# A change to a kernel

A Trainium2 kernel in Tile. Each change is traced through the code before it is run; then its result is given, and at the end why.

## The inputs

From the reference program:

~~~python
D_MODEL = 1024
BATCH = 1
SEQ = 512
DEPTH = 2
CHUNK = 64
N_EVEN = (DEPTH + 1) // 2
N_ODD = DEPTH // 2
EPS = 1e-6
LN_EPS = 1e-5
ROPE_THETA = 10000.0
CONV_DIM = D_MODEL
CONV_WIDTH = 31
RWKV_HEAD = 64
RWKV_HEADS = D_MODEL // RWKV_HEAD
RWKV_DIM = RWKV_HEADS * RWKV_HEAD
LORA_DIM = 64
GN_EPS = 64e-5
ATT_HEADS = 16
ATT_HEAD_DIM = 128
ATT_DIM = ATT_HEADS * ATT_HEAD_DIM
IDX_HEADS = 8
IDX_HEAD_DIM = 64
TOPK_MAX = 256
Q_BLOCK = 128
EVEN_SIZES = (CONV_DIM, CONV_DIM, CONV_DIM,
              RWKV_DIM, RWKV_DIM, RWKV_DIM,
              LORA_DIM, LORA_DIM, RWKV_DIM)
EVEN_COLS = sum(EVEN_SIZES)
EVEN_OUT = CONV_DIM + RWKV_DIM
ODD_SIZES = (ATT_DIM, ATT_HEAD_DIM, ATT_HEAD_DIM,
             IDX_HEADS * IDX_HEAD_DIM, IDX_HEAD_DIM, IDX_HEADS,
             ATT_DIM)
ODD_COLS = sum(ODD_SIZES)
N_MIXERS = 2
N_LRU_LAYERS = (DEPTH + 1) // 2
N_FOX_LAYERS = DEPTH // 2
LRU_WIDTH = 1536
LRU_BLOCKS = 12
LRU_BLOCK_W = LRU_WIDTH // LRU_BLOCKS
CONV_WIDTH_2 = 4
def setup_inputs(seed=0):
    out = dict(first_inputs(seed))
    for name, value in second_inputs(seed + 1).items():
        if name != "x":
            out[name + "_2"] = value
    return out
def setup_inputs(seed=0):
    import zlib
    import numpy as np
    out = dict(_drawn_inputs(seed))
    spreads = {}
    factors = {'rwkv_mu_lora': 3.111, 'rwkv_w_up': 4.76, 'lru_ba_2': 35.212, 'lru_bx_2': 8.0}
    for name, (base, spread) in spreads.items():
        noise = np.random.default_rng([zlib.crc32(name.encode()), seed]).standard_normal(out[name].shape)
        drawn = base * np.exp(spread * noise) if base else spread * noise
        out[name] = __import__('jax').numpy.asarray(drawn.astype(out[name].dtype))
    for name, factor in factors.items():
        out[name] = (out[name] * factor).astype(out[name].dtype)
    return out
~~~

## The kernel

This version passes the check below. Parts that the changes do not touch are left out, as marked.

~~~python
import contextlib
import math
from contextlib import ExitStack
import concourse.bass as bass
import concourse.tile as tile
from concourse import mybir
from concourse._compat import with_exitstack
F = mybir.dt.float32
R = mybir.dt.float32r
B16 = mybir.dt.bfloat16
I32 = mybir.dt.int32
AF = mybir.ActivationFunctionType
OP = mybir.AluOpType
AX = mybir.AxisListType.X
PSUM = bass.MemoryType.PSUM
P = 128
S = 512
D = 1024
ND = D // P
NT = S // P
EPS = 1e-6
LN_EPS = 1e-5
GN_EPS = 64e-5
E05 = math.exp(-0.5)
C = 64
NCH = S // C
# ... lines 27 to 39 left out
def cols(t, n=ND):
    return [t[:, i:i + 1] for i in range(n)]
class Ctx:
    def __init__(self, ctx, tc):
# ... lines 44 to 47 left out
        self.wp = en(tc.tile_pool(name="wp", bufs=1))
        self.keep = en(tc.tile_pool(name="keep", bufs=1))
        self.dram = en(tc.tile_pool(name="dram", bufs=1, space=bass.MemoryType.DRAM))
        self.sb = self.psp = None
        self.slots, self.pslots = {}, {}
        self.ahead = {}
        self.cb = {}
    def name(self, s):
        self.n += 1
        return f"{s}{self.n}"
    @contextlib.contextmanager
    def layer(self, name, ps, **slots):
        self.slots, self.pslots = slots, ps
        with self.tc.tile_pool(name=name, bufs=1) as self.sb:
            with self.tc.tile_pool(name=name + "p", bufs=1, space=PSUM) as self.psp:
                yield
    def t(self, tag="s", shape=(P, S), dt=F, bufs=None):
        n = self.name(tag)
        pool = self.keep if tag in KEEP else self.sb
        return pool.tile(list(shape), dt, name=n, tag=tag, bufs=bufs or KEEP.get(tag) or self.slots[tag])
    def one(self, name, shape, dt=F):
        return self.sb.tile(list(shape), dt, name=self.name(name))
    def ps(self, tag="mm"):
        return self.psp.tile([P, S], F, name=self.name("ps"), tag=tag, bufs=self.pslots[tag])
    def load_consts(self, ins):
        nc, cp = self.nc, self.const
        self.ins = ins
        self.vec = cp.tile([P, NVEC], F, name="vec")
        nc.sync.dma_start(out=self.vec, in_=ins["vec"])
        self.ident = cp.tile([P, P], F, name="ident")
        nc.sync.dma_start(out=self.ident, in_=ins["ident"])
        self.ones = cp.tile([P, P], F, name="ones")
        nc.vector.memset(self.ones, 1.0)
    def load(self, name, shape):
        t = self.one(name, shape)
        self.nc.sync.dma_start(out=t, in_=self.ins[name])
        return t
    def bias(self, v):
        if v not in self.cb:
            t = self.const.tile([P, 1], F, name=self.name("cb"))
            self.nc.vector.memset(t, float(v))
            self.cb[v] = t
        return self.cb[v]
# ... lines 91 to 100 stand in the diff
        if got:
            return got
        nc = self.nc
        raw = self.wp.tile([P, 8, P], F, name=self.name("wr"), tag="wr", bufs=3)
        nc.sync.dma_start(out=raw[:, :kn], in_=self.ins[key][idx][:, k0:k0 + kn])
        h = self.wp.tile([P, 8, P], R, name=self.name("wh"), tag="wh", bufs=2)
        l = self.wp.tile([P, 8, P], R, name=self.name("wl"), tag="wl", bufs=2)
        nc.scalar.copy(h[:, :kn], raw[:, :kn])
        nc.gpsimd.tensor_tensor(out=l[:, :kn], in0=raw[:, :kn], in1=h[:, :kn].bitcast(F), op=OP.subtract)
        return h, l
    def prefetch(self, key, idx, k0=0, kn=8):
        self.ahead[key, idx, k0] = self.wsplit(key, idx, k0, kn)
    def mm3(self, ps, w, x, first=True, last=True):
# ... lines 114 to 120 stand in the diff
        while i < len(ct):
            g = ct[i:i + group]
            group = 1
            i += len(g)
            pss = [self.ps() for _ in g]
            for k0 in range(0, KT, 8):
                kn = min(8, KT - k0)
                w = [self.wsplit(key, (*sub, c), k0, kn) for c in g]
                for k in range(kn):
                    for p, (h, l) in zip(pss, w):
                        self.mm3(p, (h[:, k], l[:, k]), xs[k0 + k], k0 + k == 0, k0 + k == KT - 1)
            for c, p in zip(g, pss):
# ... lines 133 to 139 stand in the diff
                    sl = slice(t * P, (t + 1) * P)
                    for k in range(2):
                        x = [z[:, sl] for z in xs[2 * k2 + k]]
                        self.mm3(pss[t], x, [z[:, k] for z in w], k2 + k == 0, 2 * k2 + k == len(xs) - 1)
            for t in range(NT):
                evac(g, t, pss[t])
    def split(self, src, tag, scale=None):
        nc = self.nc
        h, l = self.t(tag, dt=R), self.t(tag, dt=R)
        self.split_to(src, h, l, scale)
        return h, l
    def split_to(self, src, h, l, scale=None):
        nc = self.nc
        if scale is None:
            nc.scalar.copy(h, src)
            nc.vector.tensor_tensor(out=l, in0=src, in1=h.bitcast(F), op=OP.subtract)
        else:
            nc.scalar.mul(h, src, scale)
            nc.vector.scalar_tensor_tensor(out=l, in0=src, scalar=scale, in1=h.bitcast(F), op0=OP.mult, op1=OP.subtract)
    def bcast_tok(self, r, tag):
        d = self.t("dg", (P, NT, P), bufs=1)
        self.nc.vector.tensor_tensor(out=d, in0=self.ident.unsqueeze(1).to_broadcast([P, NT, P]), in1=r.unsqueeze(2).to_broadcast([P, NT, P]), op=OP.mult)
        p = self.ps(tag)
        self.nc.tensor.matmul(p, lhsT=self.ones, rhs=d.rearrange("p a b -> p (a b)"), start=True, stop=True)
        return p
    def col(self, n=NT):
        return self.t("col", (P, n), bufs=8)
    def normed(self, xT, r, g, shift=None):
        out = []
# ... lines 169 to 182 stand in the diff
    def add(self, x):
        K, nc = self.K, self.K.nc
        sq = K.t(self.tags[0] if self.i in (0, ND - 1) else self.tags[1])
        nc.scalar.activation(sq, x, AF.Square, scale=1.0 if self.g is None else self.g[self.i])
        if self.i == 0:
            self.acc = sq
        elif self.i == ND - 1:
            self.last = sq
# ... lines 191 to 193 left out
    def finish(self, tag):
        K, mm = self.K, self.K.nc.tensor.matmul
        p = K.ps(tag)
        for t in range(NT):
            sl = slice(t * P, (t + 1) * P)
            mm(p[:, t:t + 1], lhsT=self.acc[:, sl], rhs=K.ones[:, 0:1], start=True, stop=False)
            mm(p[:, t:t + 1], lhsT=self.last[:, sl], rhs=K.ones[:, 0:1], start=False, stop=True)
        return p[:, :NT]
def rms_cols(K, s):
    r = K.col()
    K.nc.scalar.activation(r, s, AF.Sqrt, scale=1.0 / D, bias=K.bias(EPS))
# ... lines 205 to 209 left out
    nc.scalar.activation(t, t, AF.Exp, scale=-1.0)
# ... lines 211 to 220 left out
class Ada:
    def __init__(self, K, l):
        self.K, self.l = K, l
# ... lines 224 to 230 stand in the diff
            c = K.cs[:, k:k + 1]
            for o in range(0, w, S):
                s = slice(o, o + S)
                if k == 0:
# ... lines 235 to 249 stand in the diff
    mm = nc.tensor.matmul
    W = "even_w_in"
    VAL, GLU, AG, CR, CKK, CVV, CWA, BG = 0, 8, 16, 24, 32, 40, 48, 49
    v3 = lambda z: z.rearrange("p (c t) -> p c t", t=C)
    p4 = lambda z: z[:, :256].rearrange("p (c t) -> p c t", t=C)
    hs = lambda b: slice(64 * b, 64 * b + 64)
    K.cs = K.const.tile([P, ND], F, name="cs")
# ... lines 257 to 265 stand in the diff
            xT.append(x)
# ... lines 267 to 277 stand in the diff
        up = K.load("rwkv_up", (P, D))
        tiny = K.one("tiny", (P, 72))
        ommu, ka2, ka3, wa2, cb2 = tiny[:, 0:25], tiny[:, 25:33], tiny[:, 33:41], tiny[:, 41:57], tiny[:, 57:65]
# ... lines 281 to 301 left out
        def head_sums(sqs, f):
# ... lines 303 to 309 left out
            for t in range(NT):
                nc.tensor.transpose(p[:8, t * P:(t + 1) * P], r[:, 8 * t:8 * t + 8], K.ident)
            o = K.t("hs", (8, S), bufs=1)
            nc.scalar.copy(o, p[:8])
            return o
        def head_bcast(r8, j):
            p = K.ps("t")
            mm(p, lhsT=ind8[:, j * P:(j + 1) * P], rhs=r8, start=True, stop=True)
            return p
# ... lines 319 to 325 stand in the diff
                    kT[ft] = K.t("k")
                    lerp(p, K.v("rwkv_mu_rkv", 8 + ft), ommu[:, 8 + ft:9 + ft], kT[ft])
                K.project(W, [CKK + f for f in self.fts], hT, ev_k)
                sqs = []
                for ft in self.fts:
                    sq = K.t()
                    nc.scalar.activation(sq, kT[ft], AF.Square, scale=K.v("rwkv_vec", 16 + ft))
                    sqs.append(sq)
# ... lines 334 to 341 left out
                for j, ft in enumerate(self.fts):
                    st = {}
# ... lines 344 to 353 left out
                    L = K.t()
# ... lines 355 to 362 left out
                    kk = L
# ... lines 364 to 367 left out
                    nc.scalar.activation(ak, a, AF.Identity, scale=ka2[:, ft:ft + 1], bias=ka3[:, ft:ft + 1])
                    nc.vector.tensor_tensor(out=ak, in0=kT[ft], in1=ak, op=OP.mult)
                    nc.vector.scalar_tensor_tensor(out=kk, in0=a, scalar=1.0, in1=kk, op0=OP.add, op1=OP.mult)
                    for b in range(2):
                        nc.vector.scalar_tensor_tensor(out=BK[hs(b), j, :, b], in0=v3(kk)[hs(b)], scalar=0.5, in1=v3(iP)[hs(b)], op0=OP.mult, op1=OP.mult)
                        nc.gpsimd.tensor_tensor(out=BK[hs(b), j, :, 1 - b], in0=v3(ak)[hs(b)], in1=v3(iP)[hs(b)], op=OP.mult)
                    nc.vector.scalar_tensor_tensor(out=ak, in0=st["r"], scalar=K.v("rwkv_r_k", ft), in1=ak, op0=OP.mult, op1=OP.mult)
                    p = K.ps("t")
# ... lines 376 to 384 stand in the diff
                        for b in range(2):
# ... lines 386 to 404 stand in the diff
                nc.vector.tensor_copy(Yu[:, 0:1, 1:2], Nu[:, 0:1, 1:2])
                for t in range(2, 32):
# ... lines 407 to 437 stand in the diff
                for b in range(2):
                    p = K.ps("t")
                    for j in range(4):
                        mm(p[:, j * P:(j + 1) * P], lhsT=BK[hs(b), j, c].rearrange("p a t -> p (a t)"), rhs=AR[hs(b), j, c], start=True, stop=True)
                    nc.vector.tensor_tensor(out=G[:, :, b], in0=p.rearrange("p (u t) -> p u t", t=P), in1=gmask.unsqueeze(1).to_broadcast([P, 4, P]), op=OP.mult)
                p = K.ps("t")
                for j in range(4):
                    nc.tensor.transpose(p[:, j * P:(j + 1) * P], BK[:, j, c].rearrange("p a t -> p (a t)"), K.ident)
                BKt = K.t("BKt", (P, 8, C))
                nc.scalar.copy(BKt, v3(p))
                SAV = K.t("SAV", (P, 2, 4, C))
# ... lines 449 to 455 left out
                for j in range(4):
                    for b in range(2):
                        mm(pu[hs(b), j * C:(j + 1) * C], lhsT=G[hs(1 - b), j, b, 0:C], rhs=SAV[hs(1 - b), b, j], start=True, stop=True)
                U = K.t("U", (P, 4, C))
                nc.scalar.copy(U, p4(pu))
                if ST is not None:
                    pu = K.ps("u")
                    for j in range(4):
                        for b in range(2):
                            mm(pu[hs(b), j * C:(j + 1) * C], lhsT=AR[hs(b), j, c, 0], rhs=ST[hs(b), j], start=True, stop=True)
                    nc.vector.tensor_tensor(out=U, in0=p4(pu), in1=U, op=OP.add)
# ... lines 467 to 473 stand in the diff
                    pc = K.ps("u")
                    for j in range(4):
                        for b in range(2):
                            mm(pc[hs(b), j * C:(j + 1) * C], lhsT=BKt[:, 2 * j + b], rhs=SAV[:, b, j], start=True, stop=True)
                    new = K.t("ST", (P, 4, C))
                    pcb = self.PC[:, :, c].unsqueeze(2).to_broadcast([P, 4, C])
                    if ST is None:
                        nc.vector.tensor_tensor(out=new, in0=p4(pc), in1=pcb, op=OP.mult)
                    else:
                        nc.vector.tensor_tensor(out=new, in0=p4(pc), in1=ST, op=OP.add)
                        nc.vector.tensor_tensor(out=new, in0=new, in1=pcb, op=OP.mult)
                    self.ST = new
                py = K.ps("u")
                for j in range(4):
                    for b in range(2):
# ... lines 489 to 496 stand in the diff
                    p = K.ps("t")
                    mm(p, lhsT=bcenter, rhs=self.AR[:, j, :, 0], start=True, stop=True)
                    y, sq = K.t("k"), K.t()
                    nc.scalar.copy(y, p)
                    nc.scalar.activation(sq, p, AF.Square)
                    yc.append(y)
                    sqs.append(sq)
                def f_gn(r, p):
                    nc.scalar.activation(r, p, AF.Sqrt, scale=1.0 / 64, bias=K.bias(GN_EPS))
                    nc.vector.reciprocal(r, r)
                r8 = head_sums(sqs, f_gn)
                out = []
                for j, ft in enumerate(self.fts):
# ... lines 510 to 522 stand in the diff
            st = {}
            def ev_g(c, p):
                st["g"] = K.t("fg")
                nc.scalar.activation(st["g"], p, AF.Tanh, scale=0.5)
            def ev_v(c, p):
# ... lines 528 to 589 stand in the diff
            x = K.t("x")
# ... lines 591 to 597 stand in the diff
            y = K.t()
            nc.sync.dma_start(out=y, in_=d)
            ys.append(K.split(y, "h"))
        ss = SumSq(K, tags=("k", "v"))
        def ev_o2(c, p):
            ev_o(c, p)
            ss.add(xT[c])
# ... lines 605 to 644 left out
def rope(K, p, cos, sin, half, rows=P):
    nc = K.nc
    s, t = K.t(), K.t()
    for i in range(0, rows, half):
        j = i ^ half
        nc.scalar.copy(s[i:i + half], p[j:j + half])
    nc.vector.tensor_tensor(out=t[:rows], in0=p[:rows], in1=cos[:rows], op=OP.mult)
    nc.gpsimd.tensor_tensor(out=s[:rows], in0=s[:rows], in1=sin[:rows], op=OP.mult)
    nc.vector.tensor_tensor(out=t[:rows], in0=t[:rows], in1=s[:rows], op=OP.add)
    return t
def dsa_layer(K, xT, rcol, tabs, A):
    nc = K.nc
    mm = nc.tensor.matmul
    H = 16
# ... lines 659 to 665 stand in the diff
    ki, qi = {}, []
    def ev_ki(c, p):
        t = rope(K, p, cosI, sinI, 32, 64)
        h, l = ki["x"] = K.t("ki", dt=R), K.t("ki", dt=R)
        K.split_to(t[:64], h[:64], l[:64])
# ... lines 671 to 673 left out
        nc.scalar.mul(ws[64:72], p[64:72], 8 ** -0.5)
        pt = K.ps("t")
        for t in range(NT):
            nc.tensor.transpose(pt[:, 8 * t:8 * t + 8], ws[64:72, t * P:(t + 1) * P], K.ident[64:72, 64:72])
# ... lines 678 to 684 stand in the diff
    nc.vector.tensor_copy(ci, pf)
    nc.vector.tensor_single_scalar(ci, ci, 6, op=OP.arith_shift_right)
    cid = pf
    nc.vector.tensor_copy(cid, ci)
    pt = K.ps("t")
    for t in range(NT):
        nc.tensor.transpose(pt[:, t * P:(t + 1) * P], cid[:, t * P:(t + 1) * P], K.ident)
    cq = K.one("cq", (P, NT))
    nc.vector.tensor_copy(cq, pt[:, 0:S:P])
    bias = []
    def select(t):
        qs = slice(t * P, t * P + P)
        adm, acc = K.t("adm"), K.t("acc")
        nc.vector.tensor_scalar(out=adm, in0=cid, scalar1=cq[:, t:t + 1], scalar2=None, op0=OP.is_le)
        nc.vector.tensor_scalar(out=acc, in0=adm, scalar1=1.0, scalar2=-NEG, op0=OP.subtract, op1=OP.mult)
        for h in range(8):
            r = slice(64 * (h % 2), 64 * (h % 2) + 64)
            p = K.ps("lg")
            K.mm3(p, [z[r, qs] for z in qi[h // 2]], [z[r] for z in ki["x"]])
            rl = K.t("rl")
# ... lines 705 to 717 left out
    def ev_v(c, p):
        f = K.t()
        nc.scalar.copy(f, p)
        pt = K.ps("t")
# ... lines 722 to 730 left out
    K.project(W, [CK], hT, ev_k)
    K.project(W, [CV], hT, ev_v)
    K.project(W, [0, 1], hT, ev_q)
    for t in range(1, NT):
        select(t)
        K.project(W, list(range(2 + 5 * (t - 1), min(H, 2 + 5 * t))), hT, ev_q)
    vh, vl = kv["v"]
    SC = 128 ** -0.5
# ... lines 739 to 747 stand in the diff
            mx, sm = K.t("st", (P, 1)), K.t("st", (P, 1))
            nc.vector.tensor_tensor_reduce(out=pp, in0=lg, in1=bias[t], scale=1.0, scalar=-3e38, op0=OP.add, op1=OP.max, accum_out=mx)
# ... lines 750 to 765 stand in the diff
            nc.vector.scalar_tensor_tensor(out=g, in0=g, scalar=1.0, in1=p, op0=OP.add, op1=OP.mult)
# ... lines 767 to 776 stand in the diff
    r1 = rms_cols(K, s1.finish("t"))
    m = K.col()
    nc.vector.tensor_tensor(out=m, in0=s2.finish("t"), in1=r1, op=OP.mult)
    nc.vector.tensor_tensor(out=m, in0=m, in1=r1, op=OP.mult)
    rr = K.const.tile([P, 2, NT], F, name="rr")
# ... lines 782 to 784 left out
def lru_layer(K, xT, rr):
    nc = K.nc
    NB = 12
    rp = K.bcast_tok(rr[:, 0], "t")
    for i, x in enumerate(xT):
        nc.vector.scalar_tensor_tensor(out=x, in0=x, scalar=K.v("final_g", i), in1=rp, op0=OP.mult, op1=OP.mult)
    rp = K.bcast_tok(rr[:, 1], "t")
    hT = K.normed(xT, rp, [K.v("norm_g_2", i) for i in range(ND)])
# ... lines 793 to 798 left out
    sp, sn = t[4], t[5]
# ... lines 800 to 804 left out
    ys = []
    for n0 in range(0, NB, 4):
        blk = []
        for n in range(n0, n0 + 4):
# ... lines 809 to 818 left out
            xs = K.split(xc, "xs")
# ... lines 820 to 838 left out
            def ev_g(c, p):
                g = K.t("g")
                blk.append((n, r, i, m, u, g))
                st = nc.scalar.activation(g, p, AF.Tanh, scale=0.5)
# ... lines 843 to 860 left out
def fox_layer(K, xT, rcol, out):
    nc = K.nc
    mm = nc.tensor.matmul
    rp = K.bcast_tok(rcol, "t")
    hT = K.normed(xT, rp, [K.v("norm_g_2", ND + i) for i in range(ND)])
# ... lines 866 to 871 left out
    V = [tuple(K.t("V", (P, D), R) for _ in range(2)) for _ in range(NT)]
# ... lines 873 to 891 left out
    pt = K.ps("t")
# ... lines 893 to 900 left out
    ys = []
    for pr in range(8):
        st = {}
        def ev(c, p):
            st["q" if c < 8 else "k"] = K.split(p, "qk", 0.125 if c < 8 else 1.0)
        K.project("fox_w_qkg", [pr, 8 + pr], hT, ev)
        po = [K.ps("po") for _ in range(2)]
        for b in range(2):
            hd = 2 * pr + b
# ... lines 910 to 917 stand in the diff
                lg = K.ps("lg")
                K.mm3(lg[:, :nn], [z[r, qs] for z in st["q"]], [z[r, :nn] for z in st["k"]], True, False)
                mm(lg[:, qs], lhsT=identb, rhs=maskb, start=False, stop=True)
                pp = K.t("pp")
                mx, sm = K.t("st", (P, 1)), K.t("st", (P, 1))
                nc.vector.tensor_tensor_reduce(out=pp[:, :n], in0=lg[:, :n], in1=nb[:, :n], scale=1.0, scalar=-3e38, op0=OP.add, op1=OP.max, accum_out=mx)
# ... lines 924 to 940 stand in the diff
            nc.vector.scalar_tensor_tensor(out=g, in0=g, scalar=1.0, in1=p, op0=OP.add, op1=OP.mult)
            for b in range(2):
                r = slice(64 * b, 64 * b + 64)
                nc.vector.tensor_tensor(out=g[r], in0=po[b][r], in1=g[r], op=OP.mult)
            ys.append(g)
        K.project("fox_w_qkg", [16 + pr], hT, ev_g)
    gb = K.one("gb", (P, D))
    nc.sync.dma_start(out=gb, in_=K.ins["final_g_2"].to_broadcast([P, D]))
# ... lines 949 to 958 left out
    def ev_o(g, t, p):
        xs = xtok[t][:, g * S:(g + 1) * S]
        nc.vector.tensor_tensor(out=xs, in0=xs, in1=p, op=OP.add)
        sq = K.t("s")
        nc.scalar.activation(sq, xs, AF.Square, accum_out=ss[:, t, g:g + 1])
        if g == 1:
# ... lines 965 to 968 left out
            for q in range(2):
                c = slice(q * S, q * S + S)
                nc.vector.scalar_tensor_tensor(out=xtok[t][:, c], in0=xtok[t][:, c], scalar=r, in1=gb[:, c], op0=OP.mult, op1=OP.mult)
            nc.sync.dma_start(out=out[t * P:(t + 1) * P], in_=xtok[t])
    K.project_tok("fox_w_out", [K.split(y, "h", 0.5) for y in ys], ev_o)
@with_exitstack
def tile_blocks(ctx, tc, ins, out):
    K = Ctx(ctx, tc)
# ... lines 977 to 987 stand in the diff
    return w.reshape(k // P, P, n // P, P).transpose(2, 1, 0, 3)
def _wm(w):
    return w.reshape(4, 2, P, 2, S).transpose(3, 0, 2, 1, 4).reshape(2, 4, P, 8, P)
# ... lines 991 to 1032 left out
def kernel(**inputs):
# ... lines 1034 to 1037 left out
    ins = {k[3:]: nc.dram_tensor(k, v.shape, mybir.dt.from_np(v.dtype), kind="ExternalInput").ap() for k, v in arrays.items()}
# ... lines 1039 to 1043 left out
~~~

## The check

Each version is built for the chip and then run in the instruction-level simulator with its race detector on. The run must end, and the outputs must be finite and agree with the reference within bounds. A version can fail by a data race, a semaphore race, a deadlock, NaN or inf, wrong values, a read of memory that it has not written, or a refusal by the build. The simulator fills memory that was never written with NaN and refuses most reads of bytes that still belong to an earlier tile. Tile gives a tile its slot at its first write; tiles of one tag take their slots in the order in which the code first writes them, while other ready work may be reordered; a deadlock over slots is found when the kernel is built.

## Change 1, to the kernel above

~~~diff
--- before.py
+++ after.py
@@ -91,10 +91,10 @@
     def v(self, name, i=0, n=1):
         o = VCOL[name] + i
         return self.vec[:, o:o + n]
-    def spill(self, t):
+    def spill(self, t, eng=None):
         n = self.name("sp")
         d = self.dram.tile(list(t.shape), F, name=n, tag=n)
-        self.nc.sync.dma_start(out=d, in_=t)
+        (eng or self.nc.sync).dma_start(out=d, in_=t)
         return d
     def wsplit(self, key, idx, k0, kn):
         got = self.ahead.pop((key, idx, k0), None)
@@ -114,7 +114,7 @@
         mm = self.nc.tensor.matmul
         mm(ps, lhsT=w[0], rhs=x[0], start=first, stop=False)
         mm(ps, lhsT=w[0], rhs=x[1], start=False, stop=False)
-        mm(ps, lhsT=w[1], rhs=x[0], start=False, stop=last)
+        self.last_mm = mm(ps, lhsT=w[1], rhs=x[0], start=False, stop=last).ins
     def project(self, key, ct, xs, evac, group=1, sub=()):
         KT = len(xs)
         i = 0
@@ -133,7 +133,7 @@
                 evac(c, p)
     def project_tok(self, key, xs, evac):
         for g in range(2):
-            pss = [self.ps() for _ in range(NT)]
+            pss = [self.ps(tag) for tag in ("mm", "mm", "lg", "lg")]
             for k2 in range(len(xs) // 2):
                 w = [z.rearrange("p (k a) c -> p k (a c)", k=2) for z in self.wsplit(key, (g, k2), 0, 8)]
                 for t in range(NT):
@@ -169,14 +169,13 @@
         for i, x in enumerate(xT):
             f = self.t("f")
             self.nc.vector.scalar_tensor_tensor(out=f, in0=x, scalar=g[i], in1=r, op0=OP.mult, op1=OP.mult)
-            if shift is None:
-                out.append(self.split(f, "h"))
-            else:
-                h, l = self.t("h", dt=R), self.t("h", dt=R)
-                self.nc.scalar.activation(h, f, AF.Identity, bias=shift[i])
-                self.nc.vector.scalar_tensor_tensor(out=l, in0=f, scalar=shift[i], in1=h.bitcast(F), op0=OP.add, op1=OP.subtract)
-                out.append((h, l))
+            out.append(self.split(f, "h") if shift is None else self.shifted(f, shift[i]))
         return out
+    def shifted(self, f, shift):
+        h, l = self.t("h", dt=R), self.t("h", dt=R)
+        self.nc.scalar.activation(h, f, AF.Identity, bias=shift)
+        self.nc.vector.scalar_tensor_tensor(out=l, in0=f, scalar=shift, in1=h.bitcast(F), op0=OP.add, op1=OP.subtract)
+        return h, l
 class SumSq:
     def __init__(self, K, g=None, tags=("sqa", "sq")):
         self.K, self.g, self.tags, self.i = K, g, tags, 0
@@ -224,7 +223,7 @@
         self.m = K.const.tile([P, 24], F, name=K.name("mod"))
     def part(self, j, n, tag, pstag):
         K, nc, w = self.K, self.K.nc, n * P
-        acc = K.t(tag + "a", (P, w))
+        acc = K.t("awa", (P, w))
         for k in range(ND):
             raw = K.t(tag, (P, w))
             nc.sync.dma_start(out=raw, in_=K.ins["ada_w"][self.l, k * P:(k + 1) * P, j * P:j * P + w])
@@ -235,15 +234,16 @@
                     nc.vector.tensor_scalar(out=acc[:, s], in0=raw[:, s], scalar1=c, scalar2=None, op0=OP.mult)
                 else:
                     nc.vector.scalar_tensor_tensor(out=acc[:, s], in0=raw[:, s], scalar=c, in1=acc[:, s], op0=OP.mult, op1=OP.add)
-        p = K.ps(pstag)
-        for i in range(n):
-            nc.tensor.matmul(p[:, i:i + 1], lhsT=acc[:, i * P:(i + 1) * P], rhs=K.ones[:, 0:1], start=True, stop=True)
-        nc.vector.tensor_tensor(out=self.m[:, j:j + n], in0=p[:, :n], in1=K.v("ada_b", 24 * self.l + j, n), op=OP.add)
-    def done(self):
+        def rest():
+            p = K.ps(pstag)
+            for i in range(n):
+                nc.tensor.matmul(p[:, i:i + 1], lhsT=acc[:, i * P:(i + 1) * P], rhs=K.ones[:, 0:1], start=True, stop=True)
+            nc.vector.tensor_tensor(out=self.m[:, j:j + n], in0=p[:, :n], in1=K.v("ada_b", 24 * self.l + j, n), op=OP.add)
+        return rest
+    def scale(self):
         K = self.K
         self.g1 = K.const.tile([P, ND], F, name=K.name("g1"))
         K.nc.vector.scalar_tensor_tensor(out=self.g1, in0=self.m[:, 8:16], scalar=1.0, in1=K.v("norm_g", ND * self.l, ND), op0=OP.add, op1=OP.mult)
-        self.shift, self.gate = self.m[:, 0:8], self.m[:, 16:24]
 def even_layer(K, ada1):
     nc = K.nc
     ins = K.ins
@@ -257,9 +257,9 @@
     nc.scalar.activation(K.cs, K.v("c", 0, ND), AF.Silu)
     A = Ada(K, 0)
     xT = []
-    with K.layer("ada0", {"u": 2, "t": 2}, aw=6, awa=2, f=2, sqa=2, sq=2, xs=8):
+    with K.layer("ada0", {"u": 2, "t": 2}, aw=6, awa=2, f=8, sqa=2, sq=2, xs=8):
         ss = SumSq(K)
-        A.part(8, 8, "aw", "u")
+        A.part(8, 8, "aw", "u")()
         for i in range(ND):
             x = K.t("xs")
             nc.sync.dma_start(out=x, in_=ins["xT"][:, i])
@@ -267,11 +267,17 @@
             ss.add(x)
         for c in (CWA, CKK):
             K.prefetch(W, (c,))
-        A.part(0, 8, "aw", "u")
-        A.done()
+        A.scale()
         rp = K.bcast_tok(rms_cols(K, ss.finish("t")), "t")
-        hT = K.normed(xT, rp, cols(A.g1), cols(A.shift))
-    with K.layer("even", {"mm": 3, "t": 3, "u": 2}, s=6, k=4, v=4, q4=3, no=1, Yt=4, BKt=2, SAV=2, U=2, ST=2, cu=2, fg=2, aw=2, awa=1):
+        fs = []
+        for i, x in enumerate(xT):
+            f = K.t("f")
+            nc.vector.scalar_tensor_tensor(out=f, in0=x, scalar=A.g1[:, i:i + 1], in1=rp, op0=OP.mult, op1=OP.mult)
+            fs.append(f)
+        for j in (0, 4):
+            A.part(j, 4, "aw", "u")()
+        hT = [K.shifted(f, A.m[:, i:i + 1]) for i, f in enumerate(fs)]
+    with K.layer("even", {"mm": 3, "t": 3, "u": 2}, s=6, k=4, v=4, q4=3, no=1, Yt=1, BKt=2, SAV=2, U=2, ST=2, cu=2, fg=2, mean=2, awa=1):
         ka = K.v("rwkv_vec", 24, 8)
         bones, bcenter, gmask = K.load("bones", (P, P)), K.load("bcenter", (P, P)), K.load("gmask", (P, P))
         cmask, ind2, ind8 = K.load("cmask", (P, S)), K.load("ind2", (P, 2)), K.load("ind8", (8, 4 * P))
@@ -319,7 +325,7 @@
         class Half:
             def __init__(self, hf):
                 self.hf, self.fts = hf, range(4 * hf, 4 * hf + 4)
-            def prep(self):
+            def prep(self, between):
                 kT, self.vT, self.bon = {}, {}, {}
                 def ev_k(c, p):
                     ft = c - CKK
@@ -376,9 +382,12 @@
                     mm(p, lhsT=bones, rhs=ak, start=True, stop=True)
                     nc.vector.tensor_tensor(out=a, in0=p, in1=self.vT[j], op=OP.mult)
                     self.bon[j] = K.spill(a)
+                    between(j)
             def inverse(self):
                 AR, BK = self.AR, self.BK
-                Nt, Yt, X11 = {}, {}, {}
+                No, Nu = K.t("no", (P, 4 * NCH, 32)), K.t("q4", (P, 32, 32))
+                n = K.name("sp")
+                nd = K.dram.tile([P, 4 * NCH, C], F, name=n, tag=n)
                 for j in range(4):
                     p = K.ps("t")
                     for c in range(NCH):
@@ -386,19 +395,12 @@
                             mm(p[hs(b), c * C:(c + 1) * C], lhsT=BK[hs(b), j, c, b], rhs=AR[hs(b), j, c, 0], start=True, stop=True)
                     n = K.t(shape=(P, NCH, C))
                     nc.vector.tensor_tensor(out=n, in0=v3(p), in1=gmask[:, None, 0:C].to_broadcast([P, NCH, C]), op=OP.mult)
-                    nd = K.spill(n)
-                    if j == 0:
-                        No = K.t("no", (P, 4, NCH, 32))
-                        Nu = K.t("q4", (P, 32, 32))
-                    Nt[j] = No[:, j]
-                    for b in range(2):
-                        r = 64 * b
-                        nc.sync.dma_start(out=No[r:r + 32, j], in_=nd[r:r + 32, :, 32:64])
-                    for b in range(2):
-                        for q in range(2):
-                            o = 64 * q + 16 * j + 8 * b
-                            r = 64 * b + 32 * q
-                            nc.sync.dma_start(out=Nu[o:o + 8], in_=nd[r:r + 32, :, 32 * q:32 * q + 32].rearrange("a c b -> c a b"))
+                    nc.sync.dma_start(out=nd[:, NCH * j:NCH * j + NCH], in_=n)
+                quarters = [(b, q, 64 * b + 32 * q, slice(64 * q + 32 * b, 64 * q + 32 * b + 32)) for b in range(2) for q in range(2)]
+                for b, q, r, o in quarters:
+                    nc.sync.dma_start(out=Nu[o], in_=nd[r:r + 32, :, 32 * q:32 * q + 32].rearrange("a u b -> u a b"))
+                    if q == 0:
+                        nc.sync.dma_start(out=No[r:r + 32], in_=nd[r:r + 32, :, 32:64])
                 Yu, pr = K.t("q4", (P, 32, 32)), K.t("q4", (P, 32, 32))
                 nc.gpsimd.memset(Yu, 0.0)
                 nc.gpsimd.memset(Yu.rearrange("p a b -> p (a b)")[:, 0::33], 1.0)
@@ -407,31 +409,30 @@
                     nb = Nu[:, 0:t, t].unsqueeze(1).to_broadcast([P, t, t])
                     nc.vector.tensor_tensor(out=pr[:, 0:t, 0:t], in0=Yu[:, 0:t, 0:t], in1=nb, op=OP.mult)
                     nc.vector.tensor_reduce(out=Yu[:, 0:t, t], in_=pr[:, 0:t, 0:t], op=OP.add, axis=AX)
-                nc.vector.tensor_copy(pr[0:64], Yu[0:64].rearrange("p a b -> p b a"))
-                Yd, Xd = K.spill(Yu), K.spill(pr[0:64])
-                x4 = K.t("q4", (P, 4, NCH, 32))
-                for j in range(4):
-                    y, x = K.t("Yt", (P, NCH, C)), x4[:, j]
-                    Yt[j], X11[j] = y, x
-                    for b in range(2):
-                        r = 64 * b
-                        o = 16 * j + 8 * b
-                        nc.gpsimd.memset(y[r + 32:r + 64, :, 0:32], 0.0)
-                        nc.sync.dma_start(out=y[r:r + 32, :, 0:32], in_=Yd[o:o + 8].rearrange("c a b -> a c b"))
-                        nc.sync.dma_start(out=y[r + 32:r + 64, :, 32:64], in_=Yd[64 + o:64 + o + 8].rearrange("c a b -> a c b"))
-                        nc.sync.dma_start(out=x[r:r + 32], in_=Xd[o:o + 8].rearrange("c a b -> a c b"))
+                Yd = K.spill(Yu)
+                self.last = nc.vector.tensor_copy(pr[0:64], Yu[0:64].rearrange("p a b -> p b a"))
+                Xd = K.spill(pr[0:64])
+                Yt = self.Yt = K.t("Yt", (P, 4 * NCH, C))
+                X11 = K.t("q4", (P, 4 * NCH, 32))
+                for b, q, r, o in quarters:
+                    f = lambda d, o: d[o].rearrange("u a b -> a u b")
+                    nc.sync.dma_start(out=Yt[r:r + 32, :, 32 * q:32 * q + 32], in_=f(Yd, o))
+                    if q == 0:
+                        nc.sync.dma_start(out=X11[r:r + 32], in_=f(Xd, o))
+                    else:
+                        nc.gpsimd.memset(Yt[r:r + 32, :, 0:32], 0.0)
                 for j in range(4):
                     p, p2 = K.ps("t"), K.ps("t")
                     o1 = K.t("o1", (P, NCH, 32), bufs=1)
                     for b in range(2):
                         r, r2 = slice(64 * b, 64 * b + 32), slice(64 * b + 32, 64 * b + 64)
                         for c in range(NCH):
-                            mm(p[r2, 32 * c:32 * c + 32], lhsT=Nt[j][r, c], rhs=X11[j][r, c], start=True, stop=True)
+                            mm(p[r2, 32 * c:32 * c + 32], lhsT=No[r, NCH * j + c], rhs=X11[r, NCH * j + c], start=True, stop=True)
                         nc.scalar.copy(o1[r2], p[r2, :256].rearrange("p (c t) -> p c t", t=32))
                         for c in range(NCH):
-                            mm(p2[r, 32 * c:32 * c + 32], lhsT=o1[r2, c], rhs=Yt[j][r2, c, 32:64], start=True, stop=True)
-                        nc.scalar.copy(Yt[j][r, :, 32:64], p2[r, :256].rearrange("p (c t) -> p c t", t=32))
-                self.Yt, self.ST = Yt, None
+                            mm(p2[r, 32 * c:32 * c + 32], lhsT=o1[r2, c], rhs=Yt[r2, NCH * j + c, 32:64], start=True, stop=True)
+                        nc.scalar.copy(Yt[r, NCH * j:NCH * j + NCH, 32:64], p2[r, :256].rearrange("p (c t) -> p c t", t=32))
+                self.ST = None
             def chunk(self, c):
                 AR, BK, ST = self.AR, self.BK, self.ST
                 G = K.t("q4", (P, 4, 2, P))
@@ -467,7 +468,7 @@
                 ps = K.ps("u")
                 for j in range(4):
                     for b in range(2):
-                        mm(ps[hs(b), j * C:(j + 1) * C], lhsT=self.Yt[j][hs(b), c], rhs=U[hs(b), j], start=True, stop=True)
+                        mm(ps[hs(b), j * C:(j + 1) * C], lhsT=self.Yt[hs(b), NCH * j + c], rhs=U[hs(b), j], start=True, stop=True)
                 nc.scalar.copy(SAV[0:64, 0], p4(ps)[0:64])
                 nc.vector.tensor_copy(SAV[64:128, 1], p4(ps)[64:128])
                 if c < NCH - 1:
@@ -489,8 +490,9 @@
                         o = py[hs(b), j * C:(j + 1) * C]
                         if ST is not None:
                             mm(o, lhsT=ST[hs(b), j], rhs=AR[hs(b), j, c, 1], start=True, stop=False)
-                        mm(o, lhsT=SAV[:, b, j], rhs=G[:, j, b, C:], start=ST is None, stop=True)
+                        last = mm(o, lhsT=SAV[:, b, j], rhs=G[:, j, b, C:], start=ST is None, stop=True)
                 nc.scalar.copy(AR[:, :, c, 0], p4(py))
+                return last.ins
             def finish(self, gate):
                 sqs, yc = [], []
                 for j in range(4):
@@ -510,13 +512,13 @@
                     p = head_bcast(r8, j)
                     y, bt, g = yc[j], K.t(), K.t()
                     nc.sync.dma_start(out=bt, in_=self.bon[j])
-                    nc.sync.dma_start(out=g, in_=gate[ft])
+                    nc.sync.dma_start(out=g, in_=gate[BG + ft])
                     nc.vector.scalar_tensor_tensor(out=y, in0=y, scalar=K.v("rwkv_vec", 32 + ft), in1=p, op0=OP.mult, op1=OP.mult)
                     nc.vector.scalar_tensor_tensor(out=y, in0=y, scalar=K.v("rwkv_vec", 40 + ft), in1=bt, op0=OP.add, op1=OP.add)
                     nc.vector.tensor_tensor(out=y, in0=y, in1=g, op=OP.mult)
                     out.append(K.spill(y))
                 return out
-        cv, bg = {}, {}
+        cv, gates = {}, {}
         def conv_in(ft):
             u = K.t("cu", (P, S + 30))
             nc.gpsimd.memset(u[:, 0:30], 0.0)
@@ -528,62 +530,84 @@
                 nc.vector.scalar_tensor_tensor(out=u[:, 30:], in0=st["g"], scalar=1.0, in1=p, op0=OP.add, op1=OP.mult)
             K.project(W, [GLU + ft], hT, ev_g)
             K.project(W, [VAL + ft], hT, ev_v)
-            acc = K.t("x")
+            cv[ft] = u
+        def taps(ft):
+            u, acc = cv[ft], K.t("x")
             nc.vector.tensor_scalar(out=acc, in0=u[:, 0:S], scalar1=K.v("conv_w", ft), scalar2=cb2[:, ft:ft + 1], op0=OP.mult, op1=OP.add)
             for q in range(1, 31):
                 nc.vector.scalar_tensor_tensor(out=acc, in0=u[:, q:q + S], scalar=K.v("conv_w", 8 * q + ft), in1=acc, op0=OP.mult, op1=OP.add)
             cv[ft] = acc
-        def ev_b(c, p):
+        def ev_gate(c, p):
             g = K.t("fg")
             nc.scalar.activation(g, p, AF.Silu)
-            bg[c - BG] = K.spill(g)
+            gates[c] = K.spill(g, nc.scalar)
+        def conv_stats():
+            acc = K.t("mean")
+            nc.gpsimd.tensor_tensor(out=acc, in0=cv[0], in1=cv[1], op=OP.add)
+            for i in range(2, ND):
+                nc.gpsimd.tensor_tensor(out=acc, in0=acc, in1=cv[i], op=OP.add)
+            K.project(W, [AG + f for f in range(3)], hT, ev_gate)
+            p = K.ps("mm")
+            with K.tc.issue_after(K.last_mm):
+                mm(p, lhsT=K.ones, rhs=acc, start=True, stop=True)
+            mean = K.t("mean")
+            nc.scalar.mul(mean, p, 1.0 / D)
+            for i in range(ND):
+                nc.gpsimd.tensor_tensor(out=cv[i], in0=cv[i], in1=mean, op=OP.subtract)
+                sq = K.t("cu") if i else K.t("mean")
+                nc.scalar.activation(sq[:, :S], cv[i], AF.Square)
+                if i == 0:
+                    acc = sq
+                else:
+                    nc.gpsimd.tensor_tensor(out=acc, in0=acc, in1=sq[:, :S], op=OP.add)
+            K.project(W, [AG + f for f in range(3, 8)], hT, ev_gate)
+            p = K.ps("mm")
+            with K.tc.issue_after(K.last_mm):
+                mm(p, lhsT=K.ones, rhs=acc, start=True, stop=True)
+            nc.scalar.activation(mean, p, AF.Sqrt, scale=1.0 / D, bias=K.bias(4 * LN_EPS))
+            return mean
+        def norm_conv(r):
+            nc.vector.reciprocal(r, r)
+            for i in range(ND):
+                y, g = cv[i], K.t("cu")[:, :S]
+                nc.sync.dma_start(out=g, in_=gates[AG + i])
+                nc.vector.scalar_tensor_tensor(out=y, in0=y, scalar=K.v("conv_vec", 8 + i), in1=r, op0=OP.mult, op1=OP.mult)
+                nc.scalar.activation(y, y, AF.Silu, bias=K.v("conv_vec", 16 + i))
+                nc.vector.tensor_tensor(out=y, in0=y, in1=g, op=OP.mult)
         yb = []
         H0, H1 = Half(0), Half(1)
-        H0.prep()
+        conv_in(0)
+        taps(0)
+        at = {0: lambda: conv_in(1), 1: lambda: taps(1), 2: lambda: conv_in(2), 3: lambda: taps(2)}
+        H0.prep(lambda j: at[j]())
         H0.inverse()
-        for ft in range(4):
-            conv_in(ft)
+        K.project(W, [BG + f for f in range(8)], hT, ev_gate)
         for c in range(NCH):
             H0.chunk(c)
-        for ft in range(4, 8):
-            conv_in(ft)
-        K.project(W, [BG + f for f in range(4)], hT, ev_b)
-        yb += H0.finish(bg)
-        H1.prep()
+        with K.tc.issue_after(H0.last.ins):
+            for ft in range(3, 6):
+                conv_in(ft)
+                taps(ft)
+        yb += H0.finish(gates)
+        conv_in(6)
+        taps(6)
+        at = {0: lambda: conv_in(7), 1: lambda: taps(7)}
+        H1.prep(lambda j: at.get(j, lambda: None)())
         H1.inverse()
-        K.project(W, [BG + f for f in range(4, 8)], hT, ev_b)
+        r = conv_stats()
+        with K.tc.issue_after(H1.last.ins):
+            norm_conv(r)
+        parts = [(A, 16), (A, 20), (ada1, 8), (ada1, 12), (ada1, 16), (ada1, 20), (ada1, 0), (ada1, 4)]
+        rest = None
         for c in range(NCH):
             H1.chunk(c)
-        p = K.ps("t")
-        for i in range(ND):
-            mm(p, lhsT=K.ones, rhs=cv[i], start=i == 0, stop=i == ND - 1)
-        mean = K.t("fg")
-        nc.scalar.mul(mean, p, 1.0 / D)
-        p = K.ps("t")
-        for i in range(ND):
-            nc.vector.tensor_tensor(out=cv[i], in0=cv[i], in1=mean, op=OP.subtract)
-            sq = K.t("cu")
-            nc.scalar.activation(sq, cv[i], AF.Square)
-            mm(p, lhsT=K.ones, rhs=sq, start=i == 0, stop=i == ND - 1)
-        r = K.t("fg")
-        nc.scalar.activation(r, p, AF.Sqrt, scale=1.0 / D, bias=K.bias(4 * LN_EPS))
-        nc.vector.reciprocal(r, r)
-        ya = []
-        for i in range(ND):
-            y = cv[i]
-            nc.vector.scalar_tensor_tensor(out=y, in0=y, scalar=K.v("conv_vec", 8 + i), in1=r, op0=OP.mult, op1=OP.mult)
-            nc.scalar.activation(y, y, AF.Silu, bias=K.v("conv_vec", 16 + i))
-            def ev_a(c, p):
-                g = K.t("cu")
-                nc.scalar.activation(g[:, :S], p, AF.Silu)
-                nc.vector.tensor_tensor(out=y, in0=y, in1=g[:, :S], op=OP.mult)
-            K.project(W, [AG + i], hT, ev_a)
-        for part in (16, 20, 8, 12, 0, 4):
-            ada1.part(part, 4, "aw", "t")
-        ada1.done()
-        for part in (16, 20):
-            A.part(part, 4, "aw", "t")
-        yb += H1.finish(bg)
+            if rest:
+                rest()
+            a, j = parts[c]
+            rest = a.part(j, 4, "k", "t")
+        rest()
+        ada1.scale()
+        yb += H1.finish(gates)
         ya = [K.split(cv[i], "h") for i in range(ND)]
         xT = []
         for i in range(ND):
@@ -591,7 +615,7 @@
             nc.sync.dma_start(out=x, in_=ins["xT"][:, i])
             xT.append(x)
         def ev_o(c, p):
-            nc.vector.scalar_tensor_tensor(out=xT[c], in0=p, scalar=A.gate[:, c:c + 1], in1=xT[c], op0=OP.mult, op1=OP.add)
+            nc.vector.scalar_tensor_tensor(out=xT[c], in0=p, scalar=A.m[:, 16 + c:17 + c], in1=xT[c], op0=OP.mult, op1=OP.add)
         K.project("even_w_out", list(range(ND)), ya, ev_o, sub=(0,))
         ys = []
         for d in yb:
@@ -659,7 +683,7 @@
     W = "odd_w_in"
     CK, CV, CQI, CKI, CG = 16, 17, 18, 22, 23
     rp = K.bcast_tok(rcol, "t")
-    hT = K.normed(xT, rp, cols(A.g1), cols(A.shift))
+    hT = K.normed(xT, rp, cols(A.g1), cols(A.m))
     pf, cosA, sinA, cosI, sinI = (K.one("tab", (P, S)) for _ in range(5))
     for t, d in zip((pf, cosA, sinA, cosI, sinI), tabs):
         nc.sync.dma_start(out=t, in_=d)
@@ -678,7 +702,10 @@
         ki["w"] = K.one("wi", (P, 32))
         nc.vector.tensor_copy(ki["w"], pt[:, :32])
     def ev_qi(c, p):
-        qi.append(K.split(rope(K, p, cosI, sinI, 32), "pT"))
+        if len(qi) % 2 == 0:
+            ki["q"] = [K.t("pT", (P, 2, S), R) for _ in range(2)]
+        qi.append([z[:, len(qi) % 2] for z in ki["q"]])
+        K.split_to(rope(K, p, cosI, sinI, 32), *qi[-1])
     K.project(W, [CKI, CQI], hT, lambda c, p: (ev_ki if c == CKI else ev_qi)(c, p), group=2)
     K.project(W, [CQI + i for i in range(1, 4)], hT, ev_qi)
     ci = K.t(dt=I32)
@@ -739,9 +766,11 @@
     og = []
     for hd in range(H):
         qx = K.split(rope(K, qraw[hd], cosA, sinA, 64), "qs")
-        pT = [(K.t("pT", dt=R), K.t("pT", dt=R)) for _ in range(NT)]
+        pT = []
         for t in range(NT):
             qs = slice(t * P, t * P + P)
+            if t % 2 == 0:
+                pT.append([K.t("pT", (P, NT, 2 * P), R) for _ in range(2)])
             lg = K.ps("lg")
             K.mm3(lg, [z[:, qs] for z in qx], kv["k"])
             pp = K.t("pp")
@@ -750,16 +779,17 @@
             nc.vector.tensor_scalar(out=mx, in0=mx, scalar1=-SC, scalar2=None, op0=OP.mult)
             nc.scalar.activation(pp, pp, AF.Exp, scale=SC, bias=mx, accum_out=sm)
             nc.vector.reciprocal(sm, sm)
-            nc.gpsimd.tensor_scalar(out=pp, in0=pp, scalar1=sm, scalar2=None, op0=OP.mult)
+            (nc.vector if t % 2 else nc.gpsimd).tensor_scalar(out=pp, in0=pp, scalar1=sm, scalar2=None, op0=OP.mult)
             pt = K.ps("t")
             for j in range(NT):
                 nc.tensor.transpose(pt[:, j * P:(j + 1) * P], pp[:, j * P:(j + 1) * P], K.ident)
+            o = t % 2 * P
+            K.split_to(pt.rearrange("p (j q) -> p j q", q=P), *[z[:, :, o:o + P] for z in pT[-1]])
+        po = K.ps("po")
+        for i in range(2):
             for j in range(NT):
-                K.split_to(pt[:, j * P:(j + 1) * P], pT[j][0][:, qs], pT[j][1][:, qs])
-        po = K.ps("po")
-        for j in range(NT):
-            js = slice(j * P, j * P + P)
-            K.mm3(po, (vh[:, js], vl[:, js]), pT[j], j == 0, j == NT - 1)
+                js = slice(j * P, j * P + P)
+                K.mm3(po[:, 2 * P * i:2 * P * (i + 1)], (vh[:, js], vl[:, js]), [z[:, j] for z in pT[i]], j == 0, j == NT - 1)
         def ev_g(c, p):
             g = K.t("q")
             nc.scalar.activation(g, p, AF.Tanh, scale=0.5)
@@ -767,10 +797,18 @@
             nc.vector.tensor_tensor(out=g, in0=po, in1=g, op=OP.mult)
             og.append(g)
         K.project(W, [CG + hd], hT, ev_g)
-    ys = [K.split(g, "h" if i < 8 else "pT" if i < 14 else "kk", 0.5) for i, g in enumerate(og)]
+    ys = []
+    for i, g in enumerate(og):
+        if 8 <= i < 14:
+            if i % 2 == 0:
+                y2 = [K.t("pT", (P, 2, S), R) for _ in range(2)]
+            ys.append([z[:, i % 2] for z in y2])
+            K.split_to(g, *ys[-1], 0.5)
+        else:
+            ys.append(K.split(g, "h" if i < 8 else "kk", 0.5))
     s1, s2 = SumSq(K, None, ("bias", "pp")), SumSq(K, cols(K.v("final_g", 0, ND)), ("bias", "pp"))
     def ev_o(c, p):
-        nc.vector.scalar_tensor_tensor(out=xT[c], in0=p, scalar=A.gate[:, c:c + 1], in1=xT[c], op0=OP.mult, op1=OP.add)
+        nc.vector.scalar_tensor_tensor(out=xT[c], in0=p, scalar=A.m[:, 16 + c:17 + c], in1=xT[c], op0=OP.mult, op1=OP.add)
         s1.add(xT[c])
         s2.add(xT[c])
     K.project("odd_w_out", list(range(ND)), ys, ev_o)
@@ -910,8 +948,12 @@
             r = slice(64 * b, 64 * b + 64)
             nb = K.t("nb")
             nc.sync.dma_start(out=nb, in_=nckd[hd:hd + 1].to_broadcast([P, S]))
-            pT = [(K.t("pT", dt=R), K.t("pT", dt=R)) for _ in range(NT)]
+            pT = []
             for qb in range(NT):
+                if qb % 2 == 0:
+                    pT.append([K.t("pT", (P, NT, 2 * P), R) for _ in range(2)])
+                    for z in pT[-1]:
+                        nc.scalar.mul(z[:, qb + 1, 0:P], K.ident, 0.0)
                 n = (qb + 1) * P
                 nn = max(n, 256)
                 qs = slice(qb * P, qb * P + P)
@@ -924,17 +966,15 @@
                 nc.vector.tensor_scalar(out=mx, in0=mx, scalar1=-1.0, scalar2=None, op0=OP.mult)
                 nc.scalar.activation(pp[:, :n], pp[:, :n], AF.Exp, bias=mx, accum_out=sm)
                 nc.vector.reciprocal(sm, sm)
-                nc.gpsimd.tensor_scalar(out=pp[:, :n], in0=pp[:, :n], scalar1=sm, scalar2=None, op0=OP.mult)
+                (nc.vector if qb % 2 else nc.gpsimd).tensor_scalar(out=pp[:, :n], in0=pp[:, :n], scalar1=sm, scalar2=None, op0=OP.mult)
                 pt = K.ps("t")
                 for j in range(qb + 1):
                     nc.tensor.transpose(pt[:, j * P:(j + 1) * P], pp[:, j * P:(j + 1) * P], K.ident)
-                for j in range(qb + 1):
-                    K.split_to(pt[:, j * P:(j + 1) * P], pT[j][0][:, qs], pT[j][1][:, qs])
-            for z in pT[3]:
-                nc.gpsimd.tensor_scalar(out=z[:, 2 * P:3 * P], in0=K.ident, scalar1=0.0, scalar2=None, op0=OP.mult)
-            for j in range(NT):
-                n0 = min(j, 2) * P
-                K.mm3(po[b][:, n0:], [z[:, pr * P:pr * P + P] for z in V[j]], [z[:, n0:] for z in pT[j]], j == 0, j == NT - 1)
+                o = qb % 2 * P
+                K.split_to(pt[:, :n].rearrange("p (j q) -> p j q", q=P), *[z[:, :qb + 1, o:o + P] for z in pT[-1]])
+            for i in range(2):
+                for j in range(2 * i + 2):
+                    K.mm3(po[b][:, 2 * P * i:2 * P * (i + 1)], [z[:, pr * P:pr * P + P] for z in V[j]], [z[:, j] for z in pT[i]], j == 0, j == 2 * i + 1)
         def ev_g(c, p):
             g = K.t("y")
             nc.scalar.activation(g, p, AF.Tanh, scale=0.5)
@@ -977,11 +1017,11 @@
     K.load_consts(ins)
     ada1 = Ada(K, 1)
     xT, rcol, tabs = even_layer(K, ada1)
-    with K.layer("dsa", {"mm": 2, "lg": 3, "t": 2, "po": 1}, f=1, s=4, ki=2, kk=4, qs=3, pT=12, q=17, adm=1, acc=2, rl=2, bias=4, pp=4, st=16):
+    with K.layer("dsa", {"mm": 2, "lg": 3, "t": 2, "po": 1}, f=1, s=4, ki=2, kk=4, qs=3, pT=6, q=17, adm=1, acc=2, rl=2, bias=4, pp=4, st=16):
         rr = dsa_layer(K, xT, rcol, tabs, ada1)
     with K.layer("lru", {"mm": 3, "t": 4}, f=2, xc=3, xp=2, xs=4, wax=2, wah=2, wal=2, ri=9, u=5, m=5, g=5, y=24):
         rcol = lru_layer(K, xT, rr)
-    with K.layer("fox", {"mm": 4, "lg": 1, "t": 1, "po": 2}, f=2, s=3, V=8, qk=6, nb=2, pT=12, pp=4, st=16, y=8):
+    with K.layer("fox", {"mm": 2, "lg": 2, "t": 2, "po": 2}, f=2, s=3, V=8, qk=6, nb=2, pT=6, pp=4, st=16, y=8):
         fox_layer(K, xT, rcol, out)
 def _wt(w):
     k, n = w.shape
~~~

### Trace

1. The diff in order.
   - `spill` gains a queue, `mm3` records its last instruction, and `project_tok` takes PSUM from tags mm, mm, lg, lg.
   - `shifted` is factored out. `Ada.part` returns a closure, its acc always has tag `awa`, and `scale` replaces `done`.
   - ada0: f=8, and the shift parts run as two of width 512.
   - even: Yt=1, mean=2, aw removed.
   - `inverse`: No, Nu, Yt and X11 become whole tiles indexed by u=8j+c.
   - The conv is split into `conv_in`, `taps`, `conv_stats` and `norm_conv`, interleaved with `prep`. Gates go to DRAM. Ada parts run between chunks.
   - dsa and fox: pT pairs of 4 KiB, 256-column P·V groups, softmax scaling alternating engines. fox PSUM is 2/2/2/2.

2. ada0. `fs` holds 8 f tiles in 8 slots. `g1` reads m[:, 8:16], which `A.part(8, 8, ...)()` wrote. Parts j=0 and j=4 write m[:, 0:4] and m[:, 4:8], and only then does `shifted` read m[:, i]. The acc of width 512 shares tag `awa` (2 slots) with the 1024-wide one, and slots size to the larger. `h` is rounded from f+shift, and l=(f+shift)-h, as before. Every byte read has a writer.

3. Could the prefetch starve `wh` (bufs=2)? `K.prefetch` holds CWA and CKK. `conv_in(0)` now comes before `H0.prep`, which consumes CKK. If CWA is consumed earlier, one slot is free: GLU+0 takes it, its matmuls release it, and VAL+0 takes it again while CKK keeps the other. Slots come from a free pool, so VAL need not wait for CKK. The line that consumes CWA is left out; prefetching CWA first fits its use in the setup ahead of the Half objects. wr (3) and wl (2) behave alike. Nothing printed makes a cycle.

4. `inverse` indexing. nd is [128, 32, 64], and j=0..3 write u ranges 0:8, 8:16, 16:24, 24:32, so all of it is written. quarters: (b0,q0) r=0, o=0:32; (b0,q1) r=32, o=64:96; (b1,q0) r=64, o=32:64; (b1,q1) r=96, o=96:128. Nu covers all 128 partitions, with q=0 in the first 64, so `pr[0:64]` holds the transposed first blocks. Xd has 64 rows and is read at 0:32 and 32:64 only. Partitions come from dim 0 of the SBUF side; the transposition is on the DRAM side, and 32 floats stay contiguous.

5. Is every Yt byte read written? Rows r:r+32 for q=0 get columns 0:32 by DMA and 32:64 by the last `scalar.copy` over j=0..3. Rows for q=1 get 0:32 by memset and 32:64 by DMA. The chunk matmul reads `self.Yt[hs(b), NCH * j + c]`: complete. No and X11 are read only at rows 0:32 and 64:96, the rows that `if q == 0` writes. That is consistent throughout.

6. Slots. q4=3 for Nu, Yu, pr, X11: X11 takes Nu's slot after the recursion's last read of Nu. Then G rotates. Yt is 32*64*4=8 KiB once, against 4 of 2 KiB; No stays 4 KiB. Dropping two 2 KiB `aw` and adding two 2 KiB `mean` cancels. H1's Yt and No wait for H0's chunks and combine, all earlier in the code.

7. `conv_stats` with mean=2: acc is tile 1, mean tile 2, and the i=0 square tile 3, which reuses tile 1's slot once the ones-matmul has read it. Tile 1's last reader precedes tile 3's first write, so no cycle. For i≥1, squares use `cu`, read by the gpsimd add. `mean` is overwritten by the Sqrt after all eight subtracts read it, an order that Tile tracks. Gpsimd touches only SBUF here, as the Trainium skill's PSUM page demands, since p is evacuated by ScalarE.

8. Can `issue_after` make a cycle? `K.last_mm` is traced before the mm in the block, `H0.last` before conv_in(3..5), and `H1.last` before `norm_conv`. H0.last depends on nd, Nu, Yu, pr and `t` banks, none held by later `cu`, `fg` or `mm` tiles. Edges run backwards in code only.

9. Conv order: taps(0); j=0..3 give conv_in(1), taps(1), conv_in(2), taps(2); then 3, 4, 5; then 6; then j=0,1 give 7. So all eight cv are taps results before `conv_stats`. `cu` has 2 slots and at most one u live outside its use. Gates: BG 49..56 are written before `H0.finish`, AG 16..23 in `conv_stats` before `norm_conv`. Keys match.

10. Ada parts in H1's loop: c=0 starts (A,16); c=1 runs its `rest()` first, then starts (A,20); c=7 starts (ada1,4), and the final `rest()` closes it. With awa=1, each acc is read by its closure's matmuls before the next acc is written. Raw tiles use `k`, whose kT users ended in prep. `ada1.scale()` follows the parts at 8 and 12. The gate slices m[:, 16+c] are written for both.

11. dsa. qi: lengths 0,1,2,3 make two pairs, so 4 pT slots, halves 0 and 1. A head takes 4 of 6 slots; the selects, which release qi, all come earlier. t=0 writes columns 0:128 of pair 0 for all j, t=1 128:256; t=2,3 fill pair 1. The two PV groups write 0:256 and 256:512 of one bank in sequence. Does the second `start` harm the first? The PSUM page says first_mm clears bits, not data, and the first group has issued its last matmul by then. ys 8..13 take 3 pairs, exactly 6 slots, after the heads.

12. fox. qb=0 zeroes z[:, 1, 0:128], writes j=0; qb=1 writes j=0,1 at 128:256. qb=2 zeroes z[:, 3, 0:128], writes j=0..2; qb=3 writes j=0..3. PV reads j=0,1 for pair 0 and j=0..3 for pair 1: all written. `scalar.mul` of ident by 0 is finite. Is 2/2/2/2 enough? It totals 8 banks, and `project_tok` takes exactly 2 mm and 2 lg per g, evacuated before g=1. The vector form of the softmax scale has SBUF operands, legal.

13. Forecast. The riskiest new access is the order of `conv_in(0)` against the prefetched weight slots; free-pool allocation and CKK's own matmuls close it, with CWA's consumer unprinted. Everything else traced finds its writer, slot and order, so the version should pass.

Verdict before the run: it passes the check (chance of passing: 83 in 100).

### Result

The version passed the check.

## Why change 1 passed

A near version deadlocked:

~~~text
DeadlockException: Deadlock detected!
Tile pT1153_6445 (needed by I-6447, InstTensorCopy from kernel.py::154) is waiting for a slot of tag 'pT' of pool 'dsa' (bufs=6); all of that tag's slots are held by pT1129_6313, pT1130_6314, pT1137_6357, pT1138_6358, pT1145_6401, pT1146_6402.
Tile adm1204_6706 (needed by I-6708, InstTensorScalarPtr from kernel.py::722) is waiting for a slot of tag 'adm' of pool 'dsa' (bufs=1); all of that tag's slots are held by adm1158_6460.
Tile qs1371_7615 (needed by I-7617, InstTensorTensor from kernel.py::155) is waiting for a slot of tag 'qs' of pool 'dsa' (bufs=3); all of that tag's slots are held by qs1336_7463, qs1337_7464, qs1370_7614.
[cut]
~~~

From that version to this one:

~~~diff
--- before.py
+++ after.py
@@ -703,5 +703,8 @@
         nc.vector.tensor_copy(ki["w"], pt[:, :32])
     def ev_qi(c, p):
-        qi.append(K.split(rope(K, p, cosI, sinI, 32), "pT"))
+        if len(qi) % 2 == 0:
+            ki["q"] = [K.t("pT", (P, 2, S), R) for _ in range(2)]
+        qi.append([z[:, len(qi) % 2] for z in ki["q"]])
+        K.split_to(rope(K, p, cosI, sinI, 32), *qi[-1])
     K.project(W, [CKI, CQI], hT, lambda c, p: (ev_ki if c == CKI else ev_qi)(c, p), group=2)
     K.project(W, [CQI + i for i in range(1, 4)], hT, ev_qi)
@@ -777,5 +780,5 @@
             nc.scalar.activation(pp, pp, AF.Exp, scale=SC, bias=mx, accum_out=sm)
             nc.vector.reciprocal(sm, sm)
-            nc.gpsimd.tensor_scalar(out=pp, in0=pp, scalar1=sm, scalar2=None, op0=OP.mult)
+            (nc.vector if t % 2 else nc.gpsimd).tensor_scalar(out=pp, in0=pp, scalar1=sm, scalar2=None, op0=OP.mult)
             pt = K.ps("t")
             for j in range(NT):
@@ -795,5 +798,13 @@
             og.append(g)
         K.project(W, [CG + hd], hT, ev_g)
-    ys = [K.split(g, "h" if i < 8 else "pT" if i < 14 else "kk", 0.5) for i, g in enumerate(og)]
+    ys = []
+    for i, g in enumerate(og):
+        if 8 <= i < 14:
+            if i % 2 == 0:
+                y2 = [K.t("pT", (P, 2, S), R) for _ in range(2)]
+            ys.append([z[:, i % 2] for z in y2])
+            K.split_to(g, *ys[-1], 0.5)
+        else:
+            ys.append(K.split(g, "h" if i < 8 else "kk", 0.5))
     s1, s2 = SumSq(K, None, ("bias", "pp")), SumSq(K, cols(K.v("final_g", 0, ND)), ("bias", "pp"))
     def ev_o(c, p):
@@ -956,5 +967,5 @@
                 nc.scalar.activation(pp[:, :n], pp[:, :n], AF.Exp, bias=mx, accum_out=sm)
                 nc.vector.reciprocal(sm, sm)
-                nc.gpsimd.tensor_scalar(out=pp[:, :n], in0=pp[:, :n], scalar1=sm, scalar2=None, op0=OP.mult)
+                (nc.vector if qb % 2 else nc.gpsimd).tensor_scalar(out=pp[:, :n], in0=pp[:, :n], scalar1=sm, scalar2=None, op0=OP.mult)
                 pt = K.ps("t")
                 for j in range(qb + 1):
~~~

The tight place is tag `pT` in layer `dsa`, set to `pT=6`. All four `qi` entries stay alive together, because each `select` reads `qi[h // 2]` for `h` in 0 to 7. The passing version allocates only when `len(qi) % 2 == 0`, with `ki["q"] = [K.t("pT", (P, 2, S), R) for _ in range(2)]`: lengths 0 and 2 open a pair of tiles, so four slots hold everything. After the heads, `y2` opens pairs at i = 8, 10 and 12, exactly six slots.

The near version kept `qi.append(K.split(..., "pT"))`, two tiles per entry, so eight against six. The message names six holders in three pairs (`pT1129_6313` with `pT1130_6314`, and so on) and `pT1153_6445` waiting, likely the fourth entry's `h`. `adm` is then held, likely by a `select` that cannot finish without `qi[3]`; the `qs` wait is likely downstream.

Its `ys` line would also have wanted twelve tiles; that stall was not run. The deciding rule, from the code and the message: tiles of one tag alive together must fit in `bufs`. No program was built, so nothing of the near version reaches a chip.

The trace in hindsight. The forecast was right. Step 11 decided it: two `qi` pairs make four slots, a head takes four of six, and three `ys` pairs make six; recounted, all hold. Step 13 ranked the weight prefetch as riskiest, while the near run shows `pT` was the tight tag. Step 3 rested on the left-out consumer of CWA; the pass settles that no slot cycle arises there at build.

To carry over. When a tag's tiles grow and its `bufs` shrink, recount every other user of that tag, not only the rewritten one, by how many tiles are alive together before their last reader.
